# A change to a kernel

A Trainium2 kernel in raw Bass. Each change is traced through the code before it is run; then its result is given, and at the end why.

## The inputs

From the reference program:

~~~python
D_MODEL = 1024
BATCH = 1
SEQ = 1024
DEPTH = 1
GRID_W = 64
CTX_LEN = 256
HY_WIDTH = 512
HY_ORDER = 2
HY_COLS = (HY_ORDER + 1) * HY_WIDTH
S5_WIDTH = 512
S5_GROUP = 16
S5_GROUPS = S5_WIDTH // S5_GROUP
S5_STATE = 64
MIX_WIDTH = HY_WIDTH + S5_WIDTH
IN_COLS = HY_COLS + S5_WIDTH
SHORT_CONV = 3
POS_EMB_DIM = 33
FILTER_WIDTH = 64
FILTER_OUT = HY_ORDER * 2 * HY_WIDTH
DECAY_FAST = 0.3
DECAY_SLOW = 1.5
DECAY_TARGET = 1e-2
N_EXPERTS = 16
EXPERT_FF = 2816
CAPACITY_FACTOR = 2
N_MOD = 6
NORM_EPS = 1e-6
kernel_name = "hybrid_hyena_s5_ec_dit_block"
~~~

The reference program's inputs, by name, type and shape:

~~~text
x: float32 [1, 1024, 1024]
c: float32 [1, 1024]
ctx: float32 [1, 256, 1024]
c_ctx: float32 [1024]
mod_w: float32 [1, 1024, 6144]
mod_b: float32 [1, 6144]
norm1_g: float32 [1, 1024]
norm2_g: float32 [1, 1024]
w_in: float32 [1, 1024, 2048]
w_out: float32 [1, 1024, 1024]
conv_w: float32 [1, 3, 1536]
conv_b: float32 [1, 1536]
hy_w1: float32 [1, 33, 64]
hy_b1: float32 [1, 64]
hy_freq: float32 [1, 2, 64]
hy_w2: float32 [1, 64, 64]
hy_b2: float32 [1, 64]
hy_w3: float32 [1, 64, 2048]
hy_b3: float32 [1, 2048]
hy_bias: float32 [1, 2, 512]
s5_lam_re: float32 [1, 2, 32, 64]
s5_lam_im: float32 [1, 2, 32, 64]
s5_log_step: float32 [1, 2, 32]
s5_b_re: float32 [1, 2, 32, 64, 16]
s5_b_im: float32 [1, 2, 32, 64, 16]
s5_c_re: float32 [1, 2, 32, 16, 64]
s5_c_im: float32 [1, 2, 32, 16, 64]
s5_d: float32 [1, 512]
s5_glu_w: float32 [1, 512, 512]
s5_glu_b: float32 [1, 512]
router_w: float32 [1, 1024, 16]
ex_w_gate: float32 [1, 16, 1024, 2816]
ex_w_up: float32 [1, 16, 1024, 2816]
ex_w_down: float32 [1, 16, 2816, 1024]
final_g: float32 [1024]
~~~

## The kernel

This version passes the check below. Parts that the changes do not touch are left out, as marked.

~~~python
import math
from contextlib import ExitStack
import concourse.bass as bass
import numpy as np
from concourse import mybir
F32 = mybir.dt.float32
F32R = mybir.dt.float32r
I32 = mybir.dt.int32
U32 = mybir.dt.uint32
ALU = mybir.AluOpType
ACT = mybir.ActivationFunctionType
AX = mybir.AxisListType
P = 128
D = 1024
SEQ = 1024
CTX = 256
TOK = CTX + SEQ
KD = D // P
GRID = 64
HY = 512
HQ = HY // P
S5W = 512
NG, NP, NH = 32, 64, 16
PAIRS = NG // 2
T = 8
CH = TOK // T
CCH = CTX // T
XCH = SEQ // T
EPS = 1e-6
NE, FF, CAP = 16, 2816, 128
HALF = SEQ // 2
FEATS, FW = 33, 64
ROUND = 12582912.0
TURN = 6.2831845
INV_TURN = 1.0 / (2.0 * math.pi)
NEXP = 2 * (T + 1)
LAGS = (2 * T - 1) * NH
ROWS = {"c": (0, 8), "c_ctx": (8, 8), "norm1": (16, 8), "conv": (24, 36), "conv_b": (60, 12),
        "d": (72, 4), "glu_b": (76, 4), "mod_b": (80, 16)}
NROWS = 96
# ... lines 41 to 47 stand in the diff
    def blocks(mats):
        a = np.stack([tiles(m) for m in mats], 1)
        return np.ascontiguousarray(a.reshape(P, 4, 4, 4, P).transpose(3, 0, 1, 2, 4)).astype(np.float32)
    def ang(shift):
        return [2 * np.pi * np.outer(2 * tp + par + shift, f + 0.5) / (2 * SEQ) for par in range(2)]
    quarter = [2 * np.pi * np.outer(4 * low + r, low + 0.5) / (2 * SEQ) for r in range(4)]
    cos, sin = ([fn(a) for a in quarter] for fn in (np.cos, np.sin))
    mats = np.stack([sin[0], sin[2], sin[1], sin[3], cos[1], -cos[3], cos[0], cos[2], cos[1], cos[3], sin[1], -sin[3]])
    mats = mats.reshape(2, 6, 2, P, 2, P).transpose(4, 0, 3, 1, 2, 5)
    out["dft_filter"] = np.ascontiguousarray(mats.reshape(4, P, 6, 2, P)).astype(np.float32)
# ... lines 58 to 64 stand in the diff
    omega = 2.0 * np.pi * t / SEQ
    fr = np.linspace(1e-4, bands - 1, bands)
    out["feats_t"] = np.concatenate([tt[None], np.cos(np.outer(fr, omega)), -np.sin(np.outer(fr, omega))]).astype(np.float32)
    deltas = np.abs(np.linspace(math.log(1e-2) / 0.3, math.log(1e-2) / 1.5, HY))
    out["decay"] = np.ascontiguousarray(np.exp(-np.outer(tt, deltas)).reshape(8, P, HY).transpose(1, 0, 2)).astype(np.float32)
    steps = np.concatenate([np.arange(T + 1), np.arange(T, -1, -1), np.arange(CH)])
    out["steps"] = np.tile(steps.astype(np.float32), (P, 1))
    out["identity"] = np.eye(P, dtype=np.float32)
    return out
class Links:
    def __init__(self, eng, sem):
        self.eng, self.sem, self.n = eng, sem, 0
    def __call__(self, ins):
        self.n += 1
        ins.then_inc(self.sem, 1)
        self.eng.wait_ge(self.sem, self.n)
def bcast(ap, shape):
    return ap.unsqueeze(len(shape) - 1).to_broadcast(shape)
class Core:
    def __init__(self, nc, ctx, ins, consts, out):
        self.nc, self.ctx, self.i, self.c, self.out = nc, ctx, ins, consts, out
        self.base = -(-nc.sbuf_base // 32) * 32
        self.arena = ctx.enter_context(nc.sbuf_tensor("arena", [P, 206 * 256], F32))
        self.ps = ctx.enter_context(nc.psum_tensor("psum", [P, 8, 512], F32))
        a = self.arena
        kb = 256
        def at(first, n, start=0):
            return a[:, int((start + first) * kb):int((start + first) * kb) + int(n * kb)]
        self.at = at
        self.greg = at(0, 32)
        self.x2t = at(32, 16).rearrange("p (q t) -> p q t", q=HQ)
        self.v = at(176, 16).rearrange("p (j c) -> p j c", j=8)
        self.x1 = at(0, 16).rearrange("p (j c) -> p j c", j=8)
        self.spec = at(88, 32).rearrange("p (a f c) -> p a f c", a=4, f=4)
        self.ring = at(120, 32).rearrange("p (s n) -> p s n", s=4)
        self.tmp = at(152, 24)
        self.bc = at(176, 20).rearrange("p (b n) -> p b n", b=5)
        small = at(196, 8)
        self.cols = small[:, 0:NROWS]
        self.mod_cols = small[:, 96:128].rearrange("p (j w) -> p j w", w=2)
        self.ident = small[:, 128:256]
        self.ones = small[:, 256:384]
        self.rstd = small[:, 384:400]
        self.inv_col = small[:, 400:404]
        self.scale1 = small[:, 404:420].rearrange("p (w k) -> p w k", w=2)
        self.gate_t = small[:, 420:436]
        self.idx_t = small[:, 436:452].bitcast(I32)
        self.idx_now = small[:, 452:453].bitcast(U32)
        self.inv_row = small[:, 512:1024]
        self.small = small
        self.extra = small[:, 1024:2048]
# ... lines 116 to 122 left out
        self.spec_d = dram("scratch_spec", 2, 4, P, 2048)
        self.mod_d = dram("scratch_mod", 4, D)
        self.x1_d, self.x2_d = dram("scratch_x1", P, 8, HY), dram("scratch_x2", P, HQ, SEQ)
        self.z_u = nc.dram_tensor("scratch_u", (S5W, T, CH), F32).ap()
# ... lines 127 to 130 left out
    def over(self, name, first, n, dtype=F32R):
        return self.nc.alloc_sbuf_tensor_at(name, [P, n * 256], dtype, offset=self.base + first * 1024)[:, :]
# ... lines 133 to 140 left out
def prepare(k):
    nc, ps = k.nc, k.ps
    NC = 2 * PAIRS
    QA = 4
    NU, NSLOT = 24, 3
    tt, ts, stt = nc.vector.tensor_tensor, nc.vector.tensor_scalar, nc.vector.scalar_tensor_tensor
    sd = k.greg.rearrange("p (w j c) -> p w j c", w=2, j=8)
    ring = k.at(32, 16).rearrange("p (s n) -> p s n", s=2)
    spec = [k.at(48, 16).rearrange("p (s a c) -> p s a c", s=2, a=4)] * 3 + [k.at(84, 16).rearrange("p (s a c) -> p s a c", s=2, a=4)]
# ... lines 150 to 168 left out
    t3, t4 = k.at(158.5, 2), k.at(160.5, 2)
# ... lines 170 to 181 left out
    par = k.extra
    lt = par[:, 0:96]
    dt, xr, tau = par[:, 96:128], par[:, 128:160], par[:, 160:192]
    m2, q0, q1, w0, w1s = (par[:, 192 + 32 * i:224 + 32 * i] for i in range(5))
    cneg = par[:, 512:1024].rearrange("p (c h) -> p c h", c=NC)
# ... lines 187 to 194 left out
    dmm, cp, done = (k.sem("d_" + n) for n in ("mm", "cp", "done"))
# ... lines 196 to 200 left out
    def table(eng, link, out, q, d, cre, cim, first, sign, s0, s1):
# ... lines 202 to 212 left out
        eng.tensor_tensor(o[0], o[0], m0, ALU.subtract)
# ... lines 214 to 216 left out
    with nc.Block() as block:
        @block.sync
        def _(sp):
# ... lines 220 to 222 left out
            def unit(u):
                c4, kk = divmod(u, 8)
# ... lines 225 to 235 left out
            def row_out(c4):
                sp.wait_ge(ev, c4 + 1)
                for g in range(4):
                    r, h = divmod(4 * (c4 - 1) + g, 2)
                    sp.dma_start(k.mod_d[r:r + 1, h * 512:h * 512 + 512], mod_rows[32 * g:32 * g + 1, c4 % 2, :]).then_inc(rowput, 16)
            def dft(h):
                if h >= 2:
                    sp.wait_ge(dmm, 3 * (h - 2) + 3)
                sp.dma_start(ring[:, h % 2, 0:1536], k.c["dft_filter"][h % 4].rearrange("p m k n -> p (m k n)")).then_inc(dgot[h % 2], 16)
            def spec_out(i):
                order, g = divmod(i, 2)
                sp.wait_ge(done, 6 * i + 6)
                for s in (1, 0):
                    sp.dma_start(k.spec_d[order, 2 * s + g], spec[i][:, s].rearrange("p a c -> p (a c)")).then_inc(sput[s], 16)
# ... lines 250 to 268 left out
            for r, name in enumerate(("s5_b_re", "s5_b_im")):
                sp.dma_start(raw[32 * r:32 * r + 32, :], k.i[name][0].rearrange("d (a w) p h -> (d a) (w p h)", w=2)).then_inc(rload, 16)
            for r, name in enumerate(("s5_c_re", "s5_c_im")):
# ... lines 272 to 341 left out
        def _(pe):
            def unit(u):
                c4, kk = divmod(u, 8)
# ... lines 345 to 374 left out
            def step(i):
                h, s = i // 3, i % 6
                pe.wait_ge(dgot[h % 2], 16 * (h // 2 + 1))
                if i >= 3:
                    pe.wait_ge(done, i - 2)
                m = ring[:, h % 2, 0:1536].rearrange("p (m k n) -> p m k n", m=6, k=2)
# ... lines 381 to 388 left out
            def quarter(q):
                pe.wait_ge(afree, q // 2 + 1)
                pe.wait_ge(epd, q + 1)
                for i in range(4):
                    r, d = divmod(i, 2)
# ... lines 394 to 406 left out
                for i, (r, d) in enumerate(((0, 0), (1, 0), (0, 1), (1, 1))):
# ... lines 408 to 470 left out
            pe.wait_ge(done, 12)
# ... lines 472 to 492 left out
        def _(act):
            act.dma_start(w1, k.i["hy_w1"][0]).then_inc(hload, 16)
            act.dma_start(feats, k.c["feats_t"]).then_inc(hload, 16)
            for i, src in enumerate((k.i["hy_b1"], k.i["hy_b2"], k.i["hy_freq"][0, 0:1], k.i["hy_freq"][0, 1:2])):
                act.dma_start(vec[:, i:i + 1], src.rearrange("l n -> n l")).then_inc(hload, 16)
# ... lines 498 to 513 left out
            def half_of(i):
                act.wait_ge(dmm, i + 1)
                if i >= 6:
                    act.wait_ge(done, i - 5)
                nc.scalar.activation(half[:, (i // 3) % 2, :], ps[:, 1, :], ACT.Copy).then_inc(cp, 1)
            def quarter(q):
                for i in range(4):
                    r, d = divmod(i, 2)
# ... lines 522 to 570 left out
        def _(dve):
            link = Links(dve, own)
            def hidden(layer):
# ... lines 574 to 576 left out
                link(ts(hid1, hid0, ROUND, ROUND, ALU.add, ALU.subtract))
                tt(hid1, hid0, hid1, ALU.subtract).then_inc(hready, 1)
            def kernel_rows(order, j):
# ... lines 580 to 590 left out
                tt(sd[:, 1, j, :], bw, fw, ALU.subtract).then_inc(kf, 1)
            def add_bias_tap(order):
# ... lines 593 to 600 left out
                else:
                    nc.vector.reciprocal(k.inv_col, ps[:, 7, 0:HQ]).then_inc(afree, 1)
# ... lines 603 to 607 left out
            def even(i):
# ... lines 609 to 613 left out
                tt(even_m[h % 2], ps[:, 0, :], half[:, h % 2, :], ALU.subtract).then_inc(done, 1)
                dve.wait_ge(done, i + 1)
            def odd(i):
                group, s = i // 6, i % 6
                dve.wait_ge(dmm, i + 1)
                o, b = spec[group][:, (s + 2) % 3], ps[:, 1 + s % 3, :]
                if group in (1, 2) and s < 3:
                    dve.wait_ge(sput[s - 1], 16 * group)
                if s == 1:
                    tt(o[:, 1, :], b, even_p[0], ALU.add)
                    tt(o[:, 3, :], b, even_p[0], ALU.subtract).then_inc(done, 1)
                elif s == 2:
                    tt(o[:, 1, :], b, even_m[0], ALU.subtract)
                    tt(o[:, 3, :], b, even_m[0], ALU.add).then_inc(done, 1)
                elif s == 4:
                    tt(o[:, 0, :], even_p[1], b, ALU.add)
                    tt(o[:, 2, :], even_p[1], b, ALU.subtract).then_inc(done, 1)
                else:
                    tt(o[:, 0, :], even_m[1], b, ALU.add)
                    tt(o[:, 2, :], even_m[1], b, ALU.subtract).then_inc(done, 1)
                dve.wait_ge(done, i + 1)
            def states_table(q, d):
                if q:
                    dve.wait_ge(str_, 4 * q)
                table(nc.vector, link, ep, q, d, bbar[:, 0], bbar[:, 1], (T + 2, 0), 1, t3, t4)
                if d:
                    nc.vector.tensor_copy(t3[:, 0:1], t4[:, 0:1]).then_inc(epd, 1)
            def diagonals(q):
# ... lines 642 to 645 left out
                for w in range(2):
                    p = slice(NP * w, NP * w + NP)
                    for r in range(2):
                        src = bbar[p, r].rearrange("p (d a) h -> p d a h", d=2)[:, :, QA * q:QA * q + QA, :]
                        dst = bd[p, r].rearrange("p (d a) w h -> p d a w h", d=2)[:, :, :, w, :]
                        last = nc.vector.tensor_copy(dst, src)
# ... lines 652 to 660 left out
            def steps1():
                for s in (sc[1], sc[2]):
                    link(ts(pre, s, ROUND, ROUND, ALU.add, ALU.subtract))
                    link(tt(s, s, pre, ALU.subtract))
                ts(w0, tau, float(T), None, ALU.mult).then_inc(aready, 1)
                dve.wait_ge(aready, 3)
                link(ts(w1s, w0, ROUND, ROUND, ALU.add, ALU.subtract))
                tt(k.tau8, w0, w1s, ALU.subtract)
# ... lines 669 to 674 left out
            def factors():
# ... lines 676 to 683 left out
                link(tt(q1, q1, w1s, ALU.subtract))
# ... lines 685 to 690 left out
            def scaled_inputs():
# ... lines 692 to 697 left out
                tt(bbar[:, 0], bbar[:, 0], sb[0], ALU.subtract)
# ... lines 699 to 780 left out
def mix(k):
    nc, ps = k.nc, k.ps
    NT, NX, NW, NZ = TOK // P, 5, 3, 3
# ... lines 784 to 788 left out
    last_unit = [max(i for i, (x, _) in enumerate(units) if x == n) for n in range(NCT)]
    ends = {i: n for n, i in enumerate(last_unit)}
# ... lines 791 to 802 left out
    x_high, x_low = (k.over(f"p_x{n}", 48 + 32 * i, 32).rearrange("p (k t) -> p k t", k=KD) for i, n in enumerate(("high", "low")))
    c_high, c_low = (k.over(f"p_c{n}", 112 + 8 * i, 8).rearrange("p (k t) -> p k t", k=KD) for i, n in enumerate(("high", "low")))
# ... lines 805 to 807 left out
    z_t = k.at(36, 4 * NZ).rearrange("p (s t) -> p s t", s=NZ)
# ... lines 809 to 812 left out
    cs = [(array(first), array(first + 2.5)) for first in (0, 5, 10, 170)]
    t3, t4 = array(15), array(17.5)
# ... lines 815 to 826 left out
    ss, mean, root, inv, norm, tr, ev, hhi, hlo = (k.sem("p_" + n) for n in ("ss", "mean", "root", "inv", "norm", "tr", "ev", "hhi", "hlo"))
# ... lines 828 to 840 left out
    with nc.Block() as block:
        @block.sync
        def _(sp):
            def tokens(n):
                if n >= NX:
                    sp.wait_ge(norm, n - NX + 1)
                src = k.i["x"][0, (n - 2) * P:(n - 1) * P, :] if n >= 2 else k.i["ctx"][0, n * P:(n + 1) * P, :]
                sp.dma_start(xin[:, n % NX, :], src).then_inc(got[n % NX], 16)
# ... lines 849 to 853 left out
            src = k.z_u.rearrange("(g h) s j -> s h g j", h=NH)
# ... lines 855 to 877 left out
            def chunk_inputs(q):
                if q >= 3:
                    sp.wait_ge(omm, q - 2)
                for s in range(T):
                    sp.dma_start(uc[q % 3][NH * s:NH * s + NH, :, :], src[s, :, G * q:G * q + G, :]).then_inc(ugot[q % 3], 16)
# ... lines 883 to 897 left out
            for i in range(6, len(units)):
# ... lines 899 to 911 left out
                    chunk_inputs(2)
                if i in state_at and state_at[i] + 1 < NQ:
                    in_tables(state_at[i] + 1)
                if i in output_at:
                    q = output_at[i]
                    if q + 3 < NQ:
                        chunk_inputs(q + 3)
                    if q + 1 < NQ:
                        out_tables(q + 1)
                    put_outputs(q)
                if i in (17, 19, 21, 23):
                    q = (i - 17) // 2
                    sp.wait_ge(vev, 2 * q + 2)
                    sp.dma_start(k.x1_d[:, :, q * P:(q + 1) * P], x1_out[:, q % 2]).then_inc(x1o[q], 16)
                if i in (22, 24, 26, 28):
                    q = (i - 22) // 2
                    sp.wait_ge(conv, last_unit[8 + q] + 1)
                    sp.dma_start(k.x2_d[:, q, :], z_t[:, (8 + q) % NZ, :]).then_inc(x2o[q], 16)
            sp.dma_start(k.ring[:, 0, :], k.c["dft_signal"][0].rearrange("p m k n -> p (m k n)")).then_inc(pre, 16)
            for q in range(HQ):
                sp.wait_ge(x1o[q], 16)
                sp.wait_ge(x2o[q], 16)
            for b in range(2):
                sp.wait_ge(yput[b], 16 * T * 4)
            sp.wait_ge(pre, 16)
        @block.tensor
        def _(pe):
            def turn_tokens(n):
                pe.wait_ge(norm, n + 1)
                if n >= 2:
                    pe.wait_ge(ev, n - 1)
                for kk in range(KD):
                    last = nc.tensor.transpose(ps[:, 4 + 2 * (n % 2) + kk // 4, (kk % 4) * P:(kk % 4 + 1) * P], xn[:, n % 2, kk * P:(kk + 1) * P], k.ident)
                last.then_inc(tr, 1)
            def product(i):
                n, s = units[i]
                pe.wait_ge(wlo, n + 1)
                pe.wait_ge(hlo, ready[s])
                if i >= 4:
                    pe.wait_ge(conv, i - 3)
                t = spans[s]
                o = ps[:, i % 4, 0:t.stop - t.start]
                high, low = (c_high, c_low) if s == 2 else (x_high, x_low)
                for kk in range(KD):
                    nc.tensor.matmul(o, whigh[n % NW][:, kk], high[:, kk, t], start=kk == 0, stop=False)
                    nc.tensor.matmul(o, whigh[n % NW][:, kk], low[:, kk, t], start=False, stop=False)
                    last = nc.tensor.matmul(o, wlow[n % NW][:, kk], high[:, kk, t], start=False, stop=kk == KD - 1)
                last.then_inc(mm, 1)
            def turn_channels(m):
                n, r = 4 + m // 2 if m < 8 else 8 + m // 2, m % 2
                pe.wait_ge(conv, last_unit[n] + 1)
# ... lines 963 to 969 stand in the diff
                pe.wait_ge(tgot, 16 * (q + 1))
                pe.wait_ge(ugot[q % 3], 16 * T * (q // 3 + 1))
                if q == 0:
                    pe.wait_ge(ev, NT)
                if turns_done[q]:
                    pe.wait_ge(vev, turns_done[q])
                for c in range(C):
                    d, a = divmod(c, A)
                    n = q * C + c
                    if n >= 2:
                        pe.wait_ge(sev, n - 1)
                    for w in range(2):
                        u = uc[q % 3][:, 2 * a + w, :]
                        for r in range(2):
                            o = ps[NP * w:NP * w + NP, 4 + c % 2, r * CH:(r + 1) * CH]
                            lhs = et[:, r, d, a, NP * w:NP * w + NP]
                            if d == 0:
                                last = nc.tensor.matmul(o, lhs, u, start=True, stop=True)
                            else:
                                nc.tensor.matmul(o[:, 0:CCH], lhs, u[:, CCH - 1::-1], start=True, stop=True)
                                last = nc.tensor.matmul(o[:, CCH:CH], lhs, u[:, CH - 1:CCH - 1:-1], start=True, stop=True)
                    last.then_inc(smm, 1)
            def outputs(q):
                pe.wait_ge(ogot, 16 * (1 + 2 * T) * (q + 1))
                pe.wait_ge(std, q + 1)
                if q:
                    pe.wait_ge(oev, q)
                for w in range(2):
                    for a in range(A):
                        p = slice(NP * w, NP * w + NP)
                        o = ps[:, 6 + w, a * P:(a + 1) * P]
                        nc.tensor.matmul(o, ll[:, a, w, :], uc[q % 3][:, 2 * a + w, CCH:CH], start=True, stop=False)
                        for r, st in enumerate(t12[q % 2]):
                            nc.tensor.matmul(o, ot[p, r, 0, a, :], st[p, a, CCH - 1:CH - 1], start=False, stop=False)
                            last = nc.tensor.matmul(o, ot[p, r, 1, a, :], st[p, A + a, CH - 2:CCH - 2:-1], start=False, stop=r == 1)
                last.then_inc(omm, 1)
            turn_tokens(0)
            turn_tokens(1)
            product(0)
            turn_tokens(2)
            product(1)
            turn_tokens(3)
            product(2)
            turn_tokens(4)
            turn_tokens(5)
            product(3)
            turn_tokens(6)
            turn_tokens(7)
            product(4)
            turn_tokens(8)
            turn_tokens(9)
# ... lines 1021 to 1029 left out
        def _(act):
# ... lines 1031 to 1036 left out
            def roots(ch):
                act.wait_ge(mean, ch + 1)
                nc.scalar.activation(rstd(ch), rstd(ch), ACT.Sqrt).then_inc(root, 1)
            def scaled(n):
                act.wait_ge(inv, n // 2 + 1)
# ... lines 1042 to 1053 left out
            def middle(i):
# ... lines 1055 to 1067 left out
                nc.scalar.activation(z_t[:, n % NZ, 512 * s:512 * s + 512], ps[:, i % 4, :], ACT.Identity, bias=k.cols[:, rb + c:rb + c + 1], scale=k.cols[:, r0 + 12 + c:r0 + 13 + c]).then_inc(mid, 1)
# ... lines 1069 to 1075 left out
            def sines(q):
                cos, sin = cs[q % 4]
# ... lines 1078 to 1149 left out
        def _(pool):
            for n in range(NT):
# ... lines 1152 to 1154 left out
                nc.gpsimd.tensor_tensor(low[:, :, t], h[:, n % 2], high[:, :, t].bitcast(F32), ALU.subtract).then_inc(hlo, 1)
        flat = lambda x: x.rearrange("p c j -> p (c j)")
        @block.vector
        def _(dve):
# ... lines 1159 to 1163 left out
            def inverses(ch):
                dve.wait_ge(root, ch + 1)
                nc.vector.reciprocal(rstd(ch), rstd(ch)).then_inc(inv, 1)
# ... lines 1167 to 1176 left out
            def low_part(n):
                dve.wait_ge(whi, n + 1)
                tt(wlow[n % NW], wraw[n % NW], whigh[n % NW].bitcast(F32), ALU.subtract).then_inc(wlo, 1)
            def neighbours(i):
# ... lines 1181 to 1184 left out
                o = z_t[:, n % NZ, 512 * s:512 * s + 512].rearrange("p (r t) -> p r t", t=GRID)
# ... lines 1186 to 1197 left out
            def keep(m):
                q, r = divmod(m, 2)
# ... lines 1200 to 1214 left out
            def angles(q):
                cos, sin = cs[q % 4]
# ... lines 1217 to 1221 left out
                link(ts(turn_t, sin, ROUND, ROUND, ALU.add, ALU.subtract))
                link(tt(sin, sin, turn_t, ALU.subtract))
                ts(cos, sin, 0.25, None, ALU.add).then_inc(angs, 1)
                dve.wait_ge(angs, q + 1)
                link(ts(turn_t, cos, ROUND, ROUND, ALU.add, ALU.subtract))
                tt(cos, cos, turn_t, ALU.subtract).then_inc(angc, 1)
# ... lines 1228 to 1233 left out
            def turn_in(q):
                cos, sin = cs[q % 4]
                (bre, bim), (t1, t2) = bu[q % 2], t12[q % 2]
# ... lines 1237 to 1242 left out
                tt(t1, bre, cos, ALU.mult)
                tt(t3, bim, sin, ALU.mult)
                tt(t2, bim, cos, ALU.mult)
                link(tt(t4, bre, sin, ALU.mult))
                tt(t1, t1, t3, ALU.add)
                link(tt(t2, t2, t4, ALU.subtract))
            def scans(q):
                (bre, bim), (t1, t2) = bu[q % 2], t12[q % 2]
                nc.vector.tensor_tensor_scan(flat(bre), flat(dec), flat(t1), 0.0, ALU.mult, ALU.add)
                nc.vector.tensor_tensor_scan(flat(bim), flat(dec), flat(t2), 0.0, ALU.mult, ALU.add).then_inc(scand, 1)
                dve.wait_ge(scand, q + 1)
            def turn_back(q):
                cos, sin = cs[q % 4]
                (bre, bim), (t1, t2) = bu[q % 2], t12[q % 2]
                tt(t1, bre, cos, ALU.mult)
                tt(t3, bim, sin, ALU.mult)
                tt(t2, bre, sin, ALU.mult)
                link(tt(t4, bim, cos, ALU.mult))
                tt(t1, t1, t3, ALU.subtract)
                tt(t2, t2, t4, ALU.add).then_inc(std, 1)
            means(0)
            inverses(0)
            evacuate(0)
            evacuate(1)
            means(1)
            low_part(0)
            inverses(1)
            evacuate(2)
            low_part(1)
            means(2)
            evacuate(3)
            low_part(2)
            inverses(2)
            unit(0)
            unit(1)
            evacuate(4)
            unit(2)
            means(3)
            evacuate(5)
            inverses(3)
            unit(3)
            evacuate(6)
            means(4)
            evacuate(7)
            inverses(4)
            unit(4)
            evacuate(8)
            evacuate(9)
            angles(0)
            unit(5)
            unit(6)
            unit(7)
            angles(1)
            unit(8)
            factors(0)
            angles(2)
            for q in range(NQ):
                i = 8 + 3 * q
                turn_in(q)
                unit(i + 1)
                scans(q)
                turn_back(q)
                unit(i + 2)
                if q + 3 < NQ:
                    angles(q + 3)
                if q + 1 < NQ:
                    factors(q + 1)
                unit(i + 3)
            for i in range(33, len(units)):
# ... lines 1312 to 1318 stand in the diff
    norm2 = k.at(168, 4)
    ring = [k.sem(f"l_ring{s}") for s in range(4)]
    sgot = [k.sem(f"l_spec{f}") for f in range(4)]
    mm, cp, own, done, inv, fin = (k.sem("l_" + n) for n in ("mm", "cp", "own", "done", "inv", "fin"))
    xgot, rgot, ygot, wgot, ggot, pre, gel, whi, wlo, xhi, xlo = (k.sem("l_" + n) for n in ("x", "rows", "y", "w", "gw", "pre", "gelu", "whi", "wlo", "xhi", "xlo"))
    def bank(order, f):
        return 4 * ((f + order) % 2)
    with nc.Block() as block:
# ... lines 1327 to 1337 stand in the diff
                spectra(0, f)
            sp.dma_start(k.x1, k.x1_d).then_inc(xgot, 16)
            sp.dma_start(k.x2t, k.x2_d).then_inc(xgot, 16)
            for i in range(4):
                sp.wait_ge(mm, i + 1)
                inverse(i)
                if i:
                    sp.wait_ge(done, i)
                    spectra(1, i - 1)
            sp.wait_ge(done, 4)
            spectra(1, 3)
            for par in range(2):
                sp.wait_ge(inv, 4 * par + 4)
                signal(2 * par)
                signal(2 * par + 1)
            sp.wait_ge(fin, 8)
            sp.dma_start(k.yl, k.z_y.rearrange("(q p) t j -> p q (t j)", p=P)).then_inc(ygot, 16)
            for q in range(4):
                sp.dma_start(ul[:, q, :].rearrange("p (t j) -> p t j", t=T), k.z_u[q * P:(q + 1) * P, :, CCH:CH]).then_inc(ygot, 16)
            for i in range(4):
                sp.wait_ge(mm, i + 5)
                inverse(i)
            for n, row in enumerate((k.G1, k.SH2, k.A2, k.G2)):
                sp.dma_start(k.bc[:, row, :], k.mod_d[n:n + 1, :].to_broadcast([P, D])).then_inc(rgot, 16)
            sp.dma_start(k.bc[:, k.FG, :], k.i["final_g"].rearrange("(a n) -> a n", a=1).to_broadcast([P, D])).then_inc(rgot, 16)
            sp.wait_ge(done, 8)
            sp.dma_start(k.wo, k.i["w_out"].rearrange("l (q p) n -> p (l q) n", p=P)).then_inc(wgot, 16)
            sp.dma_start(k.gw, k.i["s5_glu_w"].rearrange("l (q p) n -> p (l q) n", p=P)).then_inc(ggot, 16)
            sp.dma_start(norm2, k.i["norm2_g"].to_broadcast([P, D])).then_inc(rgot, 16)
            sp.wait_ge(ggot, 16)
        @block.tensor
        def _(pe):
            def forward(order, f, mats):
                m = k.ring[:, f, :].rearrange("p (m k n) -> p m k n", m=4, k=4)
                for mat in mats:
# ... lines 1373 to 1386 stand in the diff
                for f in range(4):
                    if order or f:
                        pe.wait_ge(ring[f], loads + 16 if f or not order else 32)
                    if f >= 2:
                        pe.wait_ge(done, 4 * order + f - 1)
                    if order == 1 and f == 0:
                        pe.wait_ge(fin, 4)
                        forward(order, f, (0, 2))
                        pe.wait_ge(fin, 8)
# ... lines 1396 to 1420 stand in the diff
                for f in range(4):
                    i = 4 * order + f
                    act.wait_ge(mm, i + 1)
                    if i >= 2:
                        act.wait_ge(done, i - 1)
                    b = bank(order, f)
                    nc.scalar.activation(half[:, f % 2, 0, :], ps[:, b + 1, :], ACT.Copy)
                    nc.scalar.activation(half[:, f % 2, 1, :], ps[:, b + 3, :], ACT.Copy).then_inc(cp, 1)
            for q in range(4):
                act.wait_ge(pre, q + 1)
                nc.scalar.activation(k.yl[:, q, :], k.yl[:, q, :], ACT.Gelu_apprx_tanh).then_inc(gel, 1)
            act.wait_ge(wgot, 16)
            act.wait_ge(inv, 12)
            for kk in (3, 0, 1):
                nc.scalar.activation(k.w_high[kk], k.wo[:, kk, :], ACT.Copy).then_inc(whi, 1)
            for q in range(4):
                act.wait_ge(fin, 13 + q)
                nc.scalar.activation(k.x_high[q], k.x2t[:, q, :], ACT.Copy).then_inc(xhi, 1)
        @block.vector
        def _(dve):
            link = Links(dve, own)
            tt = nc.vector.tensor_tensor
            def combine(order, f):
                i = 4 * order + f
                dve.wait_ge(cp, i + 1)
                dve.wait_ge(sgot[f], 16 * order + 16)
                b = bank(order, f)
                co, so = half[:, f % 2, 0, :], half[:, f % 2, 1, :]
                re, um, reb, umb = (u[:, i, :] for i in range(4))
                tt(re, ps[:, b, :], co, ALU.add)
                tt(umb, ps[:, b, :], co, ALU.subtract)
                tt(um, ps[:, b + 2, :], so, ALU.add)
                link(tt(reb, ps[:, b + 2, :], so, ALU.subtract))
                for bar, (a, m) in enumerate(((re, um), (reb, umb))):
                    kre, kim = k.spec[:, 2 * bar, f, :], k.spec[:, 2 * bar + 1, f, :]
                    t0, t1, t2, t3 = (u[:, 4 + i, :] for i in range(4))
                    tt(t0, a, kre, ALU.mult)
                    tt(t1, m, kim, ALU.mult)
                    tt(t2, m, kre, ALU.mult)
                    link(tt(t3, a, kim, ALU.mult))
                    tt(a, t0, t1, ALU.add)
# ... lines 1462 to 1477 stand in the diff
            def low_rows(q):
                dve.wait_ge(xhi, q + 1)
                tt(k.x_low[q], k.x2t[:, q, :], k.x_high[q].bitcast(F32), ALU.subtract).then_inc(xlo, 1)
            for f in range(4):
                combine(0, f)
            dve.wait_ge(xgot, 32)
            for n in range(8):
                dve.wait_ge(inv, n + 1)
                tt(k.v[:, n, :], ps[:, n % 4, :], k.x1[:, n, :], ALU.mult).then_inc(fin, 1)
            for f in range(4):
                combine(1, f)
            dve.wait_ge(ygot, 80)
            r = ROWS["d"][0]
            for q in range(4):
                nc.vector.scalar_tensor_tensor(k.yl[:, q, :], ul[:, q, :], k.cols[:, r + q:r + q + 1], k.yl[:, q, :], ALU.mult, ALU.add).then_inc(pre, 1)
            for n in range(4):
                gated(n)
            dve.wait_ge(rgot, 96)
            nc.vector.scalar_tensor_tensor(k.bc[:, k.A2, :], k.bc[:, k.A2, :], 1.0, norm2, ALU.add, ALU.mult)
            for i, kk in enumerate((3, 0, 1)):
                low_weights(i, kk)
            gated(4)
            gated(5)
            low_rows(0)
            gated(6)
            low_rows(1)
            gated(7)
            low_rows(2)
            low_rows(3)
def output_and_route(k):
    nc, ps = k.nc, k.ps
    NR = 2 * NE
    yl, gw, wo = k.yl, k.gw, k.wo
    y5 = k.at(56, 16).rearrange("p (q n) -> p q n", q=4)
    sg = k.at(72, 8).rearrange("p (s n) -> p s n", s=4)
    x2 = k.x2v
    x_high, x_low, w_high, w_low = k.x_high, k.x_low, k.w_high, k.w_low
    y_high, y_low = ([k.over(f"g_y{n}{q}", at + 4 * q, 4) for q in range(4)] for n, at in (("high", 16), ("low", 56)))
    h2 = k.at(48, 8).rearrange("p (s n) -> p s n", s=2)
    h2t = k.extra
    free = k.small[:, 512:1024]
    rw = free[:, 0:128].rearrange("p (k e) -> p k e", k=KD)
    lg = free[:, 128:256].rearrange("p (m e) -> p m e", m=8)
    red, sums = free[:, 256:288], free[:, 288:304].rearrange("p (m h) -> p m h", h=2)
    upper = free[:, 304:304 + 4 * NE].rearrange("p (n e) -> p n e", n=4)
    aff = k.at(124, 2)[0:NR, :]
    vals, vrev = (k.at(128 + i, 1)[0:NR, 0:CAP] for i in range(2))
    idx = k.at(130, 1)[0:NR, 0:CAP].bitcast(U32)
    idf, irev = (k.at(131 + i, 1)[0:NR, 0:CAP] for i in range(2))
    column = lambda m: (m % 4) * NR + (m // 4) * NE
    yhi, ylo, whi, wlo = (k.sem("g_" + n) for n in ("yhi", "ylo", "whi", "wlo"))
    mm, sig, fin, got, omm, own, xg = (k.sem("g_" + n) for n in ("mm", "sig", "fin", "got", "omm", "own", "x"))
    rgot, ss, mean, rt, hh, tr, tev, lmm, ex, exd, atr, ftr, spilled, sel_in = (
        k.sem("r_" + n) for n in ("load", "ss", "mean", "sqrt", "h2", "tr", "tev", "lmm", "ex", "exp", "atr", "ftr", "spilled", "sel"))
    put = [k.sem(f"r_put{s}") for s in range(2)]
    with nc.Block() as block:
# ... lines 1534 to 1554 left out
        def _(act):
            nc.scalar.activation(w_high[2], wo[:, 2, :], ACT.Copy).then_inc(whi, 1)
            r = ROWS["glu_b"][0]
            for n in range(8):
                q, h = divmod(n, 2)
                act.wait_ge(mm, n + 1)
                if n >= 4:
                    act.wait_ge(fin, n - 3)
                nc.scalar.activation(sg[:, n % 4, :], ps[:, n % 4, :], ACT.Sigmoid, bias=k.cols[:, r + q:r + q + 1]).then_inc(sig, 1)
            for q in range(4):
                act.wait_ge(fin, 2 * q + 2)
                nc.scalar.activation(y_high[q], y5[:, q, :], ACT.Copy).then_inc(yhi, 1)
                nc.scalar.activation(w_high[4 + q], wo[:, 4 + q, :], ACT.Copy).then_inc(whi, 1)
            def squares(n):
                m, h = divmod(n, 2)
# ... lines 1570 to 1575 left out
            def root(m):
# ... lines 1577 to 1583 left out
            for m in range(8):
                squares(2 * m)
                squares(2 * m + 1)
                root(m)
# ... lines 1588 to 1593 left out
        def _(pool):
            for i, kk in enumerate((2, 4, 5, 6, 7)):
                pool.wait_ge(whi, i + 1)
                nc.gpsimd.tensor_tensor(w_low[kk], wo[:, kk, :], w_high[kk].bitcast(F32), ALU.subtract).then_inc(wlo, 1)
        @block.tensor
        def _(pe):
            def products(n, tiles):
                m, h = divmod(n, 2)
                t, f = slice(m * P, (m + 1) * P), slice(h * 512, (h + 1) * 512)
                for kk in tiles:
# ... lines 1604 to 1623 left out
            for n in range(8):
                q, h = divmod(n, 2)
# ... lines 1626 to 1652 left out
            for n, list_ in enumerate((vals, vrev, idf, irev)):
# ... lines 1654 to 1656 left out
        def _(dve):
            link = Links(dve, own)
            for n in range(8):
                q, h = divmod(n, 2)
# ... lines 1661 to 1663 left out
                nc.vector.tensor_tensor(o, sg[:, n % 4, :].rearrange("p (t j) -> p t j", t=4), a, ALU.mult).then_inc(fin, 1)
            for q in range(4):
                dve.wait_ge(yhi, q + 1)
                nc.vector.tensor_tensor(y_low[q], y5[:, q, :], y_high[q].bitcast(F32), ALU.subtract).then_inc(ylo, 1)
            dve.wait_ge(xg, 32)
            def residual(n):
                m, h = divmod(n, 2)
# ... lines 1671 to 1674 left out
                else:
                    dve.wait_ge(fin, 8)
# ... lines 1677 to 1704 left out
            nc.vector.tensor_tensor(lg, z, bcast(mx, [P, 8, NE]), ALU.subtract).then_inc(ex, 1)
# ... lines 1706 to 1723 left out
            nc.vector.tensor_scalar(ib, both[:, 3, 1], float(HALF), None, ALU.add)
# ... lines 1725 to 1728 left out
            link(nc.vector.tensor_tensor(ia, ia, ib, ALU.subtract))
# ... lines 1730 to 1732 left out
class Weights:
    chunks = [(0, 1024), (1024, 1024), (2048, FF - 2048)]
    NCW = len(chunks)
    FT = FF // P
    KH = KD // 2
    NS, NHI = 6, 3
    DOWN = 4 * NCW
    tiles = [min(4, FF // P - 4 * d) for d in range(-(-FF // 512))]
    UNITS = DOWN + len(tiles)
    def __init__(self, k):
        assert self.UNITS % self.NS == 0 and self.UNITS % self.NHI == 0
        self.raw = [k.over(f"w_raw{s}", 16 * s, 16, F32) for s in range(self.NS)]
        self.got = [k.ctx.enter_context(k.nc.semaphore(f"e_got{s}")) for s in range(self.NS)]
        self.gate_up = [k.i[n].rearrange("l e (k p) f -> l e p k f", p=P) for n in ("ex_w_gate", "ex_w_up")]
        self.down = [k.i["ex_w_down"][:, :, 512 * d:512 * d + P * t, :].rearrange("l e (p f) n -> l e p f n", p=P) for d, t in enumerate(self.tiles)]
    def elements(self, n):
        return self.KH * self.chunks[n // 4][1] if n < self.DOWN else self.tiles[n - self.DOWN] * D
    def load(self, eng, e, n):
        s, w = n % self.NS, self.elements(n)
        if n < self.DOWN:
            f0, cols = self.chunks[n // 4]
            k0 = self.KH * (n % 2)
            src = self.gate_up[n % 4 // 2][0, bass.ds(e, 1), :, k0:k0 + self.KH, f0:f0 + cols].rearrange("e p k f -> p (e k) f")
            dst = self.raw[s][:, 0:w].rearrange("p (k f) -> p k f", k=self.KH)
        else:
            d = n - self.DOWN
            src = self.down[d][0, bass.ds(e, 1)].rearrange("e p f n -> p (e f) n")
            dst = self.raw[s][:, 0:w].rearrange("p (f n) -> p f n", f=self.tiles[d])
        eng.dma_start(dst, src).then_inc(self.got[s], 16)
def experts(k):
    nc, ps = k.nc, k.ps
    wt = k.weights
    chunks, KH, NCW, FT, NS, NHI, UNITS, DOWN, tiles = wt.chunks, wt.KH, wt.NCW, wt.FT, wt.NS, wt.NHI, wt.UNITS, wt.DOWN, wt.tiles
# ... lines 1766 to 1791 left out
    with nc.Block() as block:
# ... lines 1793 to 1829 left out
        def _(pe):
# ... lines 1831 to 1835 left out
            def transpose_act(e, c):
# ... lines 1837 to 1839 left out
                for d in (2 * c, 2 * c + 1):
                    t = tiles[d]
# ... lines 1842 to 1845 left out
            def products(e, last_e):
                pe.wait_ge(xev, e + 1)
                for n in range(UNITS):
# ... lines 1849 to 1864 left out
                    else:
# ... lines 1866 to 1869 left out
                        for i in range(tiles[d]):
# ... lines 1871 to 1918 left out
        def _(dve):
            def low_part(e, n):
                dve.wait_ge(hi_done, e * UNITS + n + 1)
                w = elements(n)
                nc.vector.tensor_tensor(low[n % NS][:, 0:w], raw[n % NS][:, 0:w], high[n % NHI][:, 0:w].bitcast(F32), ALU.subtract).then_inc(lo_done, 1)
            def low_tokens(e):
                dve.wait_ge(xhi, e + 1)
                nc.vector.tensor_tensor(xt_l, ps[:, 4:6, :].rearrange("p b n -> p (b n)"), xt_f, ALU.subtract).then_inc(xev, 1)
            def step(e, last_e):
                for n in range(UNITS):
# ... lines 1929 to 1939 left out
                    if n % 4 == 1 and 5 <= n <= DOWN + 1:
                        c = n // 4 - 1
                        dve.wait_ge(ahi, e * NCW + c + 1)
                        nc.vector.tensor_tensor(at_l[:, at_cols(c)], two(4, chunks[c][1]), at_f[:, at_cols(c)], ALU.subtract).then_inc(alo, 1)
# ... lines 1944 to 1952 left out
def finish(k):
# ... lines 1954 to 1957 left out
    ss, mean, rt, put, own = (k.sem("z_" + n) for n in ("ss", "mean", "sqrt", "put", "own"))
# ... lines 1959 to 1988 left out
def build(nc, ins, consts, out, until=99):
    with ExitStack() as ctx:
# ... lines 1991 to 1996 left out
        k.w_high = [k.over(f"g_whigh{kk}", at, 4) for kk, at in enumerate((128, 132, 136, 172, 0, 4, 8, 12))]
# ... lines 1998 to 2007 left out
def kernel(**inputs):
# ... lines 2009 to 2014 left out
    for name in _INS:
        a = _np.ascontiguousarray(inputs[name])
        arrays[f"in_{name}"] = a
        ins[name] = nc.dram_tensor(f"in_{name}", a.shape, _mybir.dt.from_np(a.dtype), kind="ExternalInput").ap()
    for name, a in shape_constants().items():
        arrays[f"const_{name}"] = a
        consts[name] = nc.dram_tensor(f"const_{name}", a.shape, _mybir.dt.from_np(a.dtype), kind="ExternalInput").ap()
    out = nc.dram_tensor("out", (1, SEQ, D), _mybir.dt.float32, kind="ExternalOutput").ap()
# ... lines 2023 to 2025 left out
~~~

## The check

Each version is built for the chip and then run in the instruction-level simulator with its race detector on. The run must end, and the outputs must be finite and agree with the reference within bounds. A version can fail by a data race, a semaphore race, a deadlock, NaN or inf, wrong values, a read of memory that it has not written, or a refusal by the build. The simulator fills memory that was never written with NaN and refuses most reads of bytes that still belong to an earlier tile.

## Change 1, to the kernel above

~~~diff
--- before.py
+++ after.py
@@ -41,7 +41,7 @@
 def shape_constants():
     low = np.arange(HALF // 2, dtype=np.float64)
     f = np.concatenate([low, HALF - 1 - low])
-    tp = np.arange(HALF, dtype=np.float64)
+    tp = np.concatenate([np.arange(0, HALF, 2), np.arange(1, HALF, 2)]).astype(np.float64)
     out = {}
     def tiles(m):
         return m.reshape(4, P, -1).transpose(1, 0, 2)
@@ -58,7 +58,7 @@
     even, odd = ang(0.5)
     out["dft_signal"] = blocks([np.cos(even), np.cos(odd), np.sin(even), np.sin(odd)])
     inv = [fn(a).T / SEQ for a in (even, odd) for fn in (np.cos, np.sin)]
-    out["dft_inverse"] = np.ascontiguousarray(np.stack([tiles(m) for m in inv])).astype(np.float32)
+    out["dft_inverse"] = np.ascontiguousarray(np.stack([m[:HALF // 2].reshape(2, P, HALF).transpose(1, 0, 2) for m in inv])).astype(np.float32)
     t = np.concatenate([np.arange(r, SEQ, 4) for r in range(4)])
     tt = np.linspace(0.0, 1.0, SEQ, dtype=np.float32)[t].astype(np.float64)
     bands = (FEATS - 1) // 2
@@ -963,7 +963,7 @@
                 pe.wait_ge(vev, m - 1 if m >= 13 else m)
                 pe.wait_ge(sev, C * NQ if m >= 11 else C * states_done[turn_unit[m]] - 1)
                 for j in range(4):
-                    src = z_t[:, n % NZ, :].rearrange("p (t r) -> p r t", r=2)[:, r, j * P:(j + 1) * P]
+                    src = z_t[:, n % NZ, :].rearrange("p (q e r) -> p r e q", e=2, r=2)[:, r, j // 2, (j % 2) * P:(j % 2 + 1) * P]
                     last = nc.tensor.transpose(ps[:, turn_bank(m), j * P:(j + 1) * P], src, k.ident)
                 last.then_inc(vtr, 1)
             def states(q):
@@ -1312,7 +1312,9 @@
                 unit(i)
 def long_convs(k):
     nc, ps = k.nc, k.ps
-    g = k.at(48, 32).rearrange("p (a f c) -> p a f c", a=4, f=4)
+    g = k.at(48, 32).rearrange("p (e a f c) -> p e a f c", e=2, a=4, f=2)
+    tile_of = (0, 2, 1, 3)
+    root = math.sqrt(0.5)
     half = k.at(152, 8).rearrange("p (b w c) -> p b w c", b=2, w=2)
     u = k.at(160, 16).rearrange("p (w c) -> p w c", w=8)
     ul = k.at(16, 16).rearrange("p (q n) -> p q n", q=4)
@@ -1327,11 +1329,11 @@
         @block.sync
         def _(sp):
             def signal(f):
-                sp.dma_start(k.ring[:, f, :], k.c["dft_signal"][f].rearrange("p m k n -> p (m k n)")).then_inc(ring[f], 16)
+                sp.dma_start(k.ring[:, f, :], k.c["dft_signal"][tile_of[f]].rearrange("p m k n -> p (m k n)")).then_inc(ring[f], 16)
             def inverse(i):
-                sp.dma_start(k.ring[:, i, :], k.c["dft_inverse"][i].rearrange("p k n -> p (k n)")).then_inc(ring[i], 16)
+                sp.dma_start(k.ring[:, i, 0:1024], k.c["dft_inverse"][i].rearrange("p k n -> p (k n)")).then_inc(ring[i], 16)
             def spectra(order, f):
-                sp.dma_start(k.spec[:, :, f, :], k.spec_d[order, f].rearrange("p (a c) -> p a c", a=4)).then_inc(sgot[f], 16)
+                sp.dma_start(k.spec[:, :, f, :], k.spec_d[order, tile_of[f]].rearrange("p (a c) -> p a c", a=4)).then_inc(sgot[f], 16)
             spectra(0, 0)
             for f in range(1, 4):
                 signal(f)
@@ -1373,14 +1375,22 @@
                     for kk in range(4):
                         last = nc.tensor.matmul(ps[:, bank(order, f) + mat, :], m[:, mat, kk, :], k.v[:, 4 * (mat % 2) + kk, :], start=kk == 0, stop=kk == 3)
                 return last
-            def backward(order, n, kks):
+            def backward(order, n, pairs):
                 par, tile = divmod(n, 4)
-                for cs in range(2):
-                    m = k.ring[:, 2 * par + cs, :].rearrange("p (k n) -> p k n", k=4)
-                    for kk in kks:
-                        a, b = m[:, kk, :], g[:, 2 * par + cs, kk, :]
-                        a, b = (a[:, tile * P:(tile + 1) * P], b) if order == 0 else (b[:, tile * P:(tile + 1) * P], a)
-                        last = nc.tensor.matmul(ps[:, bank(order, 0) + n % 4, :], a, b, start=cs + kk == 0, stop=cs == 1 and kk == 3)
+                o = ps[:, bank(order, 0) + n % 4, :]
+                for e in range(2):
+                    if order == 0 and e != tile // 2:
+                        continue
+                    for cs in range(2):
+                        m = k.ring[:, 2 * par + cs, 0:1024].rearrange("p (k n) -> p k n", k=2)
+                        for pair in pairs:
+                            a, b = m[:, pair, 256 * e:256 * e + 256], g[:, e, 2 * par + cs, pair, :]
+                            start, stop = cs + pair == 0, cs + pair == 2
+                            if order == 0:
+                                h = tile % 2
+                                last = nc.tensor.matmul(o, a[:, h * P:(h + 1) * P], b, start=start, stop=stop)
+                            else:
+                                last = nc.tensor.matmul(o[:, 256 * e:256 * e + 256], b[:, tile * P:(tile + 1) * P], a, start=start, stop=stop)
                 return last
             for order in range(2):
                 loads = 16 * (2 * order)
@@ -1396,25 +1406,21 @@
                         forward(order, f, (1, 3)).then_inc(mm, 1)
                     else:
                         forward(order, f, (0, 1, 2, 3)).then_inc(mm, 1)
-                pe.wait_ge(done, 4 * order + 3)
+                pe.wait_ge(done, 4 * order + 2)
                 pe.wait_ge(ring[0], loads + 16)
                 pe.wait_ge(ring[1], loads + 32)
+                if order == 0:
+                    pe.wait_ge(done, 3)
                 for n in range(4):
-                    backward(order, n, (0, 1, 2))
+                    backward(order, n, (0,))
                 pe.wait_ge(done, 4 * order + 4)
                 for n in range(4):
-                    par, tile = divmod(n, 4)
-                    for cs in range(2):
-                        m = k.ring[:, cs, :].rearrange("p (k n) -> p k n", k=4)
-                        a, b = m[:, 3, :], g[:, cs, 3, :]
-                        a, b = (a[:, tile * P:(tile + 1) * P], b) if order == 0 else (b[:, tile * P:(tile + 1) * P], a)
-                        last = nc.tensor.matmul(ps[:, bank(order, 0) + n, :], a, b, start=False, stop=cs == 1)
-                    last.then_inc(inv, 1)
+                    backward(order, n, (1,)).then_inc(inv, 1)
                 pe.wait_ge(ring[2], loads + 32)
                 pe.wait_ge(ring[3], loads + 32)
                 for n in range(4, 8):
                     pe.wait_ge(fin, 8 * order + n - 3)
-                    backward(order, n, range(4)).then_inc(inv, 1)
+                    backward(order, n, (0, 1)).then_inc(inv, 1)
         @block.scalar
         def _(act):
             for order in range(2):
@@ -1462,16 +1468,35 @@
                     link(tt(m, t2, t3, ALU.subtract))
                 if order == 1 and f == 0:
                     dve.wait_ge(inv, 8)
-                tt(g[:, 0, f, :], re, umb, ALU.add)
-                tt(g[:, 1, f, :], um, reb, ALU.add)
-                tt(g[:, 2, f, :], re, umb, ALU.subtract)
-                tt(g[:, 3, f, :], um, reb, ALU.subtract).then_inc(done, 1)
+                gp, gm = g[:, 0, :, f // 2, :], g[:, 1, :, f // 2, :]
+                if f % 2 == 0:
+                    tt(gm[:, 0, :], re, umb, ALU.add)
+                    tt(gm[:, 1, :], um, reb, ALU.add)
+                    tt(gm[:, 2, :], re, umb, ALU.subtract)
+                    tt(gm[:, 3, :], um, reb, ALU.subtract).then_inc(done, 1)
+                    dve.wait_ge(done, i + 1)
+                    return
+                t0, t1, t2, t3 = (u[:, 4 + i, :] for i in range(4))
+                tt(t0, re, um, ALU.add)
+                tt(t1, umb, reb, ALU.add)
+                tt(t2, re, um, ALU.subtract)
+                link(tt(t3, umb, reb, ALU.subtract))
+                tt(re, t0, t1, ALU.add)
+                tt(um, t2, t3, ALU.add)
+                tt(reb, t3, t2, ALU.subtract)
+                link(tt(umb, t0, t1, ALU.subtract))
+                for a, m in enumerate((re, um, reb, umb)):
+                    last = nc.vector.scalar_tensor_tensor(gp[:, a, :], m, root, gm[:, a, :], ALU.mult, ALU.add)
+                link(last)
+                for a, m in enumerate((re, um, reb, umb)):
+                    last = nc.vector.scalar_tensor_tensor(gm[:, a, :], m, -root, gm[:, a, :], ALU.mult, ALU.add)
+                last.then_inc(done, 1)
                 dve.wait_ge(done, i + 1)
             def gated(n):
                 par, tile = divmod(n, 4)
                 dve.wait_ge(inv, 9 + n)
-                o = k.x2t[:, tile, :].rearrange("p (t r) -> p r t", r=2)[:, par, :]
-                nc.vector.scalar_tensor_tensor(o, ps[:, bank(1, 0) + n % 4, :], k.inv_col[:, tile:tile + 1], o, ALU.mult, ALU.mult).then_inc(fin, 1)
+                o = k.x2t[:, tile, :].rearrange("p (q e r) -> p r e q", e=2, r=2)[:, par]
+                nc.vector.scalar_tensor_tensor(o, ps[:, bank(1, 0) + n % 4, :].rearrange("p (e q) -> p e q", e=2), k.inv_col[:, tile:tile + 1], o, ALU.mult, ALU.mult).then_inc(fin, 1)
             def low_weights(i, kk):
                 dve.wait_ge(whi, i + 1)
                 tt(k.w_low[kk], k.wo[:, kk, :], k.w_high[kk].bitcast(F32), ALU.subtract).then_inc(wlo, 1)
~~~

### Trace

1. The hunks, in order.
   - `tp` becomes even indices, then odd ones. This permutes the time rows and columns of the DFT tables.
   - `dft_inverse` keeps 256 frequencies, shape (4, 128, 2, 512).
   - `turn_channels` reads `z_t` through a (q e r) view into `ps[:, turn_bank(m)]`.
   - `g` is reshaped to (e, a, f, c); `tile_of` and `root` are added.
   - `signal`, `inverse` and `spectra` use permuted source tiles or 1024 columns, on semaphores `ring` and `sgot`.
   - `backward` is rewritten on `e`, `cs`, `pair`, with outputs in banks `bank(order, 0) + n % 4`.
   - The PE waits on `done` change, and passes over `kks` become passes over pairs.
   - `combine` folds mirrored frequencies into `g`.
   - `gated` uses a (q e r) view with PSUM split as (e q).

2. Time permutation. With t = 4q + 2e + r, tp = 2q + e, so even tp means e = 0. Transposed tile j reads e = `j // 2` and q from `(j % 2) * P`: j = 0 gives tp 0, 2, ..., 254; j = 2 gives tp 1, 3, .... This matches `np.arange(0, HALF, 2)` followed by the odd indices. `gated` selects `[:, par]`, leaving (e, q) with 2 by 256, and the PSUM view is also (e, q). The orders agree.

3. Frequency permutation. `f` holds low, then 511 - low. With `tile_of = (0, 2, 1, 3)`, loop index 1 loads tile 2, whose partition p is frequency 511 - p, the mirror of tile 0's partition p. Indices 2 and 3 pair tiles 1 and 3 alike. `spectra` takes the same mapping, and index 0 is tile 0, which agrees with the preload of `dft_signal[0]` at the end of the previous phase. No mismatch remains.

4. Is the fold right? The time factor is τ = 2tp + par + 0.5 and the mirrored angle is πτ/2 - θ. For par 0, e 0: cos θ' = r(cos θ + sin θ), sin θ' = r(cos θ - sin θ), with r = √½. The cosine term then gains r(re + umb + um + reb), which is `t0 + t1`; the sine term gains r(re + umb - um - reb), which is `t2 + t3`. For par 1 the gains are r(um - reb - re + umb) = `t3 - t2` and r(re - umb + um - reb) = `t0 - t1`. Odd tp flips the sign, which `-root` does. The list `(re, um, reb, umb)` has that order. The algebra holds.

5. Ordering inside `combine`. The bar loop ends in `link(tt(m, t2, t3, ...))`, so re, um, umb and reb are complete before the new t0 to t3. Two further links separate those sums from their overwriting and the sums from their use. `link(last)` separates the `gp` writes, which read `gm`, from the overwriting of `gm`. The even tile's `gm` is closed by `dve.wait_ge(done, i + 1)` before its early return. On reuse in order 1, `dve.wait_ge(inv, 8)` guards the order 0 readers.

6. Loads and extents. `inverse` moves 2 × 512 = 1024 elements per partition, and `backward` reads `0:1024`. For ring 1 the counts are signal 16, inverse 32, signal 48, inverse 64; PE waits for 48 before order 1's forward and 64 before its backward (`loads + 32`). Ring 0 goes 16, 32, 48, and the wait `loads + 16` is 48. `g` has 2·4·2·512 = 8192 elements, the 32 KiB it had. The fp32 scalar operations on SBUF raise no operand issue.

7. PSUM banks against the loosened wait, order 0. `bank(0, 0)` is 0, so backward writes banks 0 to 3. Forward f = 2 also used banks 0 to 3. `if order == 0: pe.wait_ge(done, 3)` waits for combine(0, 2), which has then read them, and which itself waited on ACT's `cp`. Order 0 is closed.

8. The same for order 1. `bank(1, 0)` = 4·(1 % 2) = 4, and `bank(1, 2)` = 4·(3 % 2) = 4. Backward n = 0..3 writes banks 4 to 7, the banks that forward (1, 2) filled and that combine(1, 2) reads at `b` and `b + 2`, with ACT reading `b + 1` and `b + 3`. The wait is now `done >= 4*1 + 2 = 6`, the end of combine(1, 1). The removed wait was 7, the end of combine(1, 2).

9. Does another line order them? Forward f = 3 waits `done, 4 * order + f - 1` = 6. `ring[0]` at 48 and `ring[1]` at 64 follow from `mm` 5 and 6 on the sync queue, which waits for no `done` there. `fin` 8 belongs to order 0. PE has no wait on `cp` in the printed code. `done` 8 comes only after the first pass. Nothing puts combine(1, 2)'s reads, or ACT's copies of banks 5 and 7, before the writes. In time, forward f = 3 may outlast those reads, but that is timing, not an order. The Trainium skill's PSUM page asks for a semaphore guard per bank and quadrant, since a TensorE write against another engine's access is a hardware error. This is an unordered access pair.

10. Accumulation groups in order 1. For n = 0 with pairs `(0,)`: e = 0 starts on columns 0 to 255; then e = 1, cs = 0 starts on columns 256 to 511 of the same bank. By the same PSUM page, a start clears the written bits of the whole 2 KiB bank on the quadrants it writes, here all four, so columns 0 to 255 lose theirs. In the second pass, `backward(order, n, (1,))` at cs = 0 has `start` false, so e = 0 overwrites its pair 0 partial instead of adding. For n = 4..7, pairs `(0, 1)` finish e = 0 before e = 1 starts, so those are intact. In order 0 one `e` per bank runs, so it is intact too. Half the columns of four even-time output tiles therefore lose pair 0: wrong, finite values on every schedule.

11. Weighing. Two faults stand. The missing order of step 8 is present in every run, since no semaphore chain exists, and it is met at the first order 1 backward matmul. The bit clearing of step 10 is also certain, but it takes effect in the later pass and shows only when outputs are compared. A detector that judges by order should report the bank 4 to 7 conflict first. If it judged only by overlap in time, wrong values would follow instead. The forecast is a data race between PE and the readers of combine(1, 2)'s banks.

Verdict before the run: it fails with a data race (chance of passing: 3 in 100).

### Result

The version failed with a data race.

~~~text
PsumBankConflict: PSUM bank conflict (core 0): PE WRITE(psum) and the earlier DVE READ(psum) both use PSUM bank 4, partitions 0-31, and nothing orders them: the earlier instruction is DVE instruction #774 and engine PE is only synchronized with DVE instructions through #772.
Prior Instruction I-5293 : DVE TensorTensor out=[dt.float32@arena_set+42496:[[52736, 128], [1, 512]]] in=[dt.float32@psum_set+2048:[[4096, 128], [1, 512]], dt.float32@arena_set+38912:[[52736, 128], [1, 512]]] op=AluOpType.subtract 
Current Instruction I-4933 :  PE Matmult wait:S[l_ring1]>=64 out=[dt.float32@psum_set+2048:[[4096, 128], [1, 256]]] in=[dt.float32@arena_set+30720:[[52736, 128], [1, 256]], dt.float32@arena_set+12288:[[52736, 128], [1, 128]]] start_tensor_calc=True stop_tensor_calc=False tile_size=(128, 128) tile_position=(0, 0) 
~~~

## Trying a fix

Steps 8 and 9 name this fault: DVE #774, reading bank 4, is a combine(1, 2) read; PE, ordered only through #772, had waited for `done` 6. A repair must wait for 7 before the first write. Step 10's second `start` per bank needs mending too.

~~~diff
--- before.py
+++ after.py
@@ -1386,5 +1386,5 @@
                         for pair in pairs:
                             a, b = m[:, pair, 256 * e:256 * e + 256], g[:, e, 2 * par + cs, pair, :]
-                            start, stop = cs + pair == 0, cs + pair == 2
+                            start, stop = cs + pair == 0 and (order == 0 or e == 0), cs + pair == 2
                             if order == 0:
                                 h = tile % 2
@@ -1407,9 +1407,7 @@
                     else:
                         forward(order, f, (0, 1, 2, 3)).then_inc(mm, 1)
-                pe.wait_ge(done, 4 * order + 2)
+                pe.wait_ge(done, 4 * order + 3)
                 pe.wait_ge(ring[0], loads + 16)
                 pe.wait_ge(ring[1], loads + 32)
-                if order == 0:
-                    pe.wait_ge(done, 3)
                 for n in range(4):
                     backward(order, n, (0,))
~~~

`done` 7 follows combine(1, 2), which itself waited for ACT's `cp`, so both readers of banks 4 to 7 are ordered. In order 1 only `e` 0 starts; its clear covers the bank, so `e` 1 first overwrites and pass two adds to both halves. Order 0 still starts its single `e`. No semaphore count changes. The remaining risks are the unstarted second half, if the check objects to it, and accuracy of the fold. Chance of passing: 88 in 100.

The patched version stopped with an error in the simulator.

~~~text
RuntimeError: I-4951: start=False matmul into psum outside an open accumulation group in that PSUM bank (none started, already stopped, or the data belongs to another group): missing start=True?
~~~

### A second try, on top of the first

The first try's cause stands, but its patch fell short. PE passed the instruction of the old conflict, and the run stopped at I-4951. In order 1 `e` 0 now opens the bank's only group. Yet `stop` is still true whenever `cs + pair == 2`, so in the second pass of n = 0 the `e` 0 matmul closes the group before `e` 1 issues its two with `start` false. The numbers suit this: sixteen matmuls of the first pass precede it, with each `e` 1 accepted while the group was open. The patch added a shared start and left one stop per half. A repair can give the bank one stop too, on the last matmul of `e` 1; a new start there would again clear the bits of unfinished data.

~~~diff
--- before.py
+++ after.py
@@ -1386,5 +1386,6 @@
                         for pair in pairs:
                             a, b = m[:, pair, 256 * e:256 * e + 256], g[:, e, 2 * par + cs, pair, :]
-                            start, stop = cs + pair == 0 and (order == 0 or e == 0), cs + pair == 2
+                            start = cs + pair == 0 and (order == 0 or e == 0)
+                            stop = cs + pair == 2 and (order == 0 or e == 1)
                             if order == 0:
                                 h = tile % 2
~~~

Each order 1 bank now has one group: `e` 0 starts it, pass two's last `e` 1 matmul stops it, and `inv` is raised on that matmul. For n = 4..7 the same holds within one call, and order 0 keeps its single `e` with both flags. Banks differ across n, so the interleaving is harmless. What remains is whether the fold's values stay within bounds; steps 2 to 4 recount correctly. Chance of passing: 91 in 100.

The patched version passed the check.

The run confirms that the `done` wait and the single start and stop per order 1 bank pass together; neither hunk was tested alone, nor was the patched version run on a chip. The `done` wait cures the reported fault, and the single start keeps the partial sums. The single stop only meets the simulator's rule for groups: on trn2 a stop mark has no observable effect, so the second try changes nothing that a chip computes. Order 1 gives up starting pair 0 at `done` 6; the fold stays. "Banks differ across n" holds only within each set of four: `n % 4` gives n = 4..7 the same banks, guarded by `fin`.

## Why change 1 failed

TensorE and a reading engine that share a PSUM bank and quadrant need a semaphore order; the Trainium skill's PSUM page gives the rule. Before the change, `pe.wait_ge(done, 4 * order + 3)` supplied it, and since `combine` waits for `cp`, ACT's copies too. On a chip an overlap is a collision error with wrong data; whether these accesses overlap there was not run. A start clears the whole bank's written bits on the quadrants it writes, so column groups may share one start; the simulator also wants the group open until its last matmul.

The trace in hindsight. Steps 8 and 9 decided it, and they hold. Step 11's doubt, whether the detector judges by order, is settled by "nothing orders them". Step 10's lost partial sums were never run, since the check stopped earlier; they follow from the clearing of a whole bank. Step 11 was too sure that this fault shows only when outputs are compared: the first try's message shows that the simulator also checks accumulation groups, and it may have refused these groups before any comparison. The first try removed the second start but left a stop per half, which the simulator refused. The patched version has one start and one stop for each order 1 group.

To carry over. When a wait before the first write to reused PSUM banks is lowered, compute the bank index for every order and check that the new count still covers the last reader. When one bank's columns are filled in parts, check that no start falls while another part is unfinished, and, for the simulator, that the shared group stops only on its last matmul.
